# A change to a kernel

A Trainium2 kernel in Tile for eight cores. Each change is traced through the code before it is run; then its result is given, and at the end why.

## The reference

~~~python
import jax, jax.numpy as jnp
from jax import lax
import numpy as np
D_MODEL = 2048
BATCH = 1
SEQ = 256
DEPTH = 1
MIX_WIDTH = D_MODEL
POOL_WIDTH = D_MODEL // 2
POOL_WINDOWS = (2, 4, 8, 16)
N_POOL_GROUPS = len(POOL_WINDOWS)
POOL_GROUP_DIM = POOL_WIDTH // N_POOL_GROUPS
HGRN_WIDTH = MIX_WIDTH - POOL_WIDTH
HGRN_EXPAND = 128
HGRN_HEADS = HGRN_WIDTH // HGRN_EXPAND
HGRN_HEAD_I = HGRN_WIDTH // HGRN_HEADS
HGRN_QK = HGRN_HEADS * HGRN_EXPAND
IN_WIDTH = POOL_WIDTH + 2 * HGRN_QK + 2 * HGRN_WIDTH
CHUNK = 64
D_FF = 5632
N_MOD = 9
EPS = 1e-6
kernel_name = "hybrid_pool_hgrn2_macaron_adaln"
def rmsnorm(x, w):
    xf = x.astype(jnp.float32)
    y = xf * lax.rsqrt(jnp.mean(xf * xf, axis=-1, keepdims=True) + EPS)
    return (y * w.astype(jnp.float32)).astype(x.dtype)
def modulate(h, shift, scale):
    return h * (1.0 + scale[:, None, :]) + shift[:, None, :]
def swiglu(h, w_gate, w_up, w_down):
    return (jax.nn.silu(h @ w_gate) * (h @ w_up)) @ w_down
def causal_multiscale_pool(u):
    B, S, G, Cg = u.shape
    uf = u.astype(jnp.float32)
    wmax = max(POOL_WINDOWS)
    cs = jnp.cumsum(uf, axis=1)
    csp = jnp.pad(cs, ((0, 0), (wmax, 0), (0, 0), (0, 0)))
    t = jnp.arange(S)
    means = []
    for g, w in enumerate(POOL_WINDOWS):
        win = csp[:, wmax:, g] - csp[:, wmax - w:wmax - w + S, g]
        cnt = jnp.minimum(t + 1, w).astype(jnp.float32)
        means.append(win / cnt[None, :, None])
    mean = jnp.stack(means, axis=2)
    return (mean - uf).astype(u.dtype)
def hgrn2_chunk_scan(q, k, v, logf):
    B, S, H, Dk = q.shape
    Dv = v.shape[-1]
    N = S // CHUNK
    def to_chunks(a):
        return a.reshape(B, N, CHUNK, H, a.shape[-1]).transpose(1, 0, 3, 2, 4)
    qc, kc, vc, gc = to_chunks(q), to_chunks(k), to_chunks(v), to_chunks(logf)
    causal = jnp.tril(jnp.ones((CHUNK, CHUNK), dtype=bool))
    def step(s_prev, inp):
        qb, kb, vb, gb = inp
        b = jnp.cumsum(gb, axis=2)
        diff = b[:, :, :, None, :] - b[:, :, None, :, :]
        decay = jnp.exp(jnp.where(causal[:, :, None], diff, -jnp.inf))
        attn = jnp.einsum('bhtd,bhsd,bhtsd->bhts', qb, kb, decay)
        o = (jnp.einsum('bhts,bhsv->bhtv', attn, vb)
             + jnp.einsum('bhtd,bhdv->bhtv', qb * jnp.exp(b), s_prev))
        b_last = b[:, :, -1:, :]
        s_new = (jnp.exp(b_last[:, :, 0, :])[..., None] * s_prev
                 + jnp.einsum('bhsd,bhsv->bhdv', kb * jnp.exp(b_last - b), vb))
        return s_new, o
    s0 = jnp.zeros((B, H, Dk, Dv), jnp.float32)
    _, o = lax.scan(step, s0, (qc, kc, vc, gc))
    return o.transpose(1, 0, 3, 2, 4).reshape(B, S, H, Dv)
def setup_float32(seed: int = 0) -> dict:
    key = jax.random.key(0)
    ks = jax.random.split(key, 20)
    L, D = DEPTH, D_MODEL
    nrm = jax.random.normal
    return {
        "x": nrm(ks[0], (BATCH, SEQ, D), jnp.float32),
        "c": nrm(ks[1], (BATCH, D), jnp.float32),
        "w_ada": nrm(ks[2], (L, D, N_MOD * D), jnp.float32) * (0.5 * D ** -0.5),
        "b_ada": nrm(ks[3], (L, N_MOD * D), jnp.float32) * 0.01,
        "norm1_w": 1.0 + 0.02 * nrm(ks[4], (L, D), jnp.float32),
        "ffn1_gate": nrm(ks[5], (L, D, D_FF), jnp.float32) * D ** -0.5,
        "ffn1_up": nrm(ks[6], (L, D, D_FF), jnp.float32) * D ** -0.5,
        "ffn1_down": nrm(ks[7], (L, D_FF, D), jnp.float32) * D_FF ** -0.5,
        "norm2_w": 1.0 + 0.02 * nrm(ks[8], (L, D), jnp.float32),
        "w_in": nrm(ks[9], (L, D, IN_WIDTH), jnp.float32) * D ** -0.5,
        "pool_w": nrm(ks[10], (L, N_POOL_GROUPS, POOL_GROUP_DIM, POOL_GROUP_DIM), jnp.float32) * POOL_GROUP_DIM ** -0.5,
        "pool_scale": 1.0 + 0.1 * nrm(ks[11], (L, POOL_WIDTH), jnp.float32),
        "lb_logits": 0.1 * nrm(ks[12], (L + 1, HGRN_QK), jnp.float32),
        "gnorm_w": 1.0 + 0.02 * nrm(ks[13], (L, HGRN_HEAD_I), jnp.float32),
        "w_out": nrm(ks[14], (L, MIX_WIDTH, D), jnp.float32) * MIX_WIDTH ** -0.5,
        "norm3_w": 1.0 + 0.02 * nrm(ks[15], (L, D), jnp.float32),
        "ffn2_gate": nrm(ks[16], (L, D, D_FF), jnp.float32) * D ** -0.5,
        "ffn2_up": nrm(ks[17], (L, D, D_FF), jnp.float32) * D ** -0.5,
        "ffn2_down": nrm(ks[18], (L, D_FF, D), jnp.float32) * D_FF ** -0.5,
        "final_norm_w": 1.0 + 0.02 * nrm(ks[19], (D,), jnp.float32),
    }
def reference_float32(x, c, w_ada, b_ada, norm1_w, ffn1_gate, ffn1_up, ffn1_down, norm2_w, w_in,
              pool_w, pool_scale, lb_logits, gnorm_w, w_out, norm3_w, ffn2_gate, ffn2_up,
              ffn2_down, final_norm_w):
    B, S, _ = x.shape
    p = jax.nn.softmax(lb_logits.astype(jnp.float32), axis=0)
    lb_all = jnp.cumsum(p, axis=0) - p[0]
    c_act = jax.nn.silu(c)
    splits = [POOL_WIDTH, POOL_WIDTH + HGRN_QK, POOL_WIDTH + 2 * HGRN_QK,
              POOL_WIDTH + 2 * HGRN_QK + HGRN_WIDTH]
    for l in range(DEPTH):
        mod = c_act @ w_ada[l] + b_ada[l]
        sh1, sc1, g1, sh2, sc2, g2, sh3, sc3, g3 = jnp.split(mod, N_MOD, axis=-1)
        h = modulate(rmsnorm(x, norm1_w[l]), sh1, sc1)
        x = x + 0.5 * g1[:, None, :] * swiglu(h, ffn1_gate[l], ffn1_up[l], ffn1_down[l])
        h = modulate(rmsnorm(x, norm2_w[l]), sh2, sc2)
        z = h @ w_in[l]
        zp, zq, zf, zi, zg = jnp.split(z, splits, axis=-1)
        u = zp.reshape(B, S, N_POOL_GROUPS, POOL_GROUP_DIM)
        pooled = causal_multiscale_pool(u)
        y_pool = (jnp.einsum('bsgc,gcd->bsgd', pooled, pool_w[l]).reshape(B, S, POOL_WIDTH)
                  * pool_scale[l])
        lb = lb_all[l + 1]
        forget = lb + (1.0 - lb) * jax.nn.sigmoid(zf.astype(jnp.float32))
        qh = jax.nn.silu(zq.astype(jnp.float32)).reshape(B, S, HGRN_HEADS, HGRN_EXPAND)
        kh = (1.0 - forget).reshape(B, S, HGRN_HEADS, HGRN_EXPAND)
        gh = jnp.log(forget).reshape(B, S, HGRN_HEADS, HGRN_EXPAND)
        vh = zi.astype(jnp.float32).reshape(B, S, HGRN_HEADS, HGRN_HEAD_I)
        o = hgrn2_chunk_scan(qh, kh, vh, gh)
        o = rmsnorm(o, gnorm_w[l]) * jax.nn.silu(
            zg.astype(jnp.float32).reshape(B, S, HGRN_HEADS, HGRN_HEAD_I))
        y_hgrn = o.reshape(B, S, HGRN_WIDTH).astype(x.dtype)
        mix = jnp.concatenate([y_pool.astype(x.dtype), y_hgrn], axis=-1) @ w_out[l]
        x = x + g2[:, None, :] * mix
        h = modulate(rmsnorm(x, norm3_w[l]), sh3, sc3)
        x = x + 0.5 * g3[:, None, :] * swiglu(h, ffn2_gate[l], ffn2_up[l], ffn2_down[l])
    return rmsnorm(x, final_norm_w)
_drawn_inputs = setup_float32
def setup_float32(seed=0):
    import zlib
    import numpy as np
    out = dict(_drawn_inputs(seed))
    spreads = {}
    factors = {'b_ada': 5.355,
     'norm1_w': 8.0,
     'norm2_w': 8.0,
     'pool_scale': 9.099,
     'lb_logits': 8.0,
     'gnorm_w': 27.175,
     'norm3_w': 31.44,
     'final_norm_w': 25.599}
    for name, (base, spread) in spreads.items():
        noise = np.random.default_rng([zlib.crc32(name.encode()), seed]).standard_normal(out[name].shape)
        drawn = base * np.exp(spread * noise) if base else spread * noise
        out[name] = __import__('jax').numpy.asarray(drawn.astype(out[name].dtype))
    for name, factor in factors.items():
        out[name] = (out[name] * factor).astype(out[name].dtype)
    return out
def setup_inputs():
    return {k: jnp.asarray(v).astype(jnp.bfloat16) for k, v in setup_float32(0).items()}
def reference(**inputs):
    out = reference_float32(**{k: v.astype(jnp.float32) for k, v in inputs.items()})
    return jax.tree.map(lambda v: v.astype(jnp.bfloat16), out)
~~~

## The kernel

This version passes the check below. Parts that the changes do not touch are left out, as marked.

~~~python
from contextlib import ExitStack
import numpy as np
import ml_dtypes
import concourse.bass as bass
import concourse.tile as tile
from concourse import mybir
BF = mybir.dt.bfloat16
F32 = mybir.dt.float32
AF = mybir.ActivationFunctionType
OP = mybir.AluOpType
AX = mybir.AxisListType
G = [list(range(8))]
D = 2048
EPS = 1e-6
WINDOWS = (2, 4, 8, 16)
LO_LEVELS = (16, 8, 4, 2, 1)
# ... lines 17 to 35 left out
def _mask_table():
    p = np.arange(128) % 32
    t = np.arange(32)
    m = np.zeros((128, 6, 32), np.float32)
    for l, b in enumerate(LO_LEVELS):
# ... lines 41 to 53 stand in the diff
        if len(last) >= 3:
            tc.add_manual_dep(
                d.ins, last[-3].ins.name,
                mybir.DependencyInfo(mybir.DependencyClass.Sync, mybir.DependencyReason.DATA),
                reason="bulk loads stay few in flight")
        last.append(d)
        return d
    with tc.sbuf_pool(name="one", bufs=1) as one, tc.sbuf_pool(name="rot", bufs=2) as rot, \
            tc.sbuf_pool(name="ada", bufs=3) as adap, \
            tc.psum_pool(name="gu", bufs=6) as pgu, tc.psum_pool(name="mm", bufs=2) as pmm:
        def S(shape, dt, name):
            return one.tile(shape, dt, name=name)
        wbuf = S([128, 16 * 1408], BF, "wbuf")
        gu1 = gu2 = wbuf[:].rearrange("p (k f) -> p k f", k=16)
        wi = wbuf[:, 12288:].rearrange("p (k j f) -> p k j f", k=16, j=5)
        stage = ExitStack()
        cur = [stage.enter_context(tc.sbuf_pool(name="first", bufs=1))]
        def L(shape, dt, name):
            return cur[0].tile(shape, dt, name=name)
        def next_stage(name):
# ... lines 74 to 103 stand in the diff
        nc.vector.memset(onesf[:], 1.0)
        epsc = S([128, 1], F32, "epsc")
        nc.vector.memset(epsc[:], EPS)
        act = S([128, 6, 256], BF, "act")
# ... lines 108 to 110 left out
        xT = S([128, 2, 256], F32, "xT")
        send = [S([128, 8, 256], BF, f"send{c}") for c in range(2)]
        rb = [S([128, 8, 256], BF, f"rb{c}") for c in range(2)]
        ub = [S([128, 8, 256], BF, f"ub{c}") for c in range(2)]
        mrecv = S([128, 8, 4], F32, "mrecv")
        shrecv = [S([128, 8, 2], F32, f"shrecv{i}") for i in range(2)]
        ssrecv = [S([128, 8, 2], F32, f"ssrecv{i}") for i in range(3)]
        mod = S([128, 9, 2], F32, "mod")
        cols = S([128, 47], F32, "cols")
        cact = S([128, 16], BF, "cact")
# ... lines 121 to 127 stand in the diff
            for c in range(2):
                for k in range(16):
# ... lines 130 to 141 stand in the diff
        nc.vector.reciprocal(out=ce[:], in_=ce[:])
        nc.vector.tensor_mul(out=cact[:], in0=ce[:], in1=cols[:, 0:16])
# ... lines 144 to 176 stand in the diff
                load(wd[:, k, :], src[64 + 128 * k:192 + 128 * k, :])
            load(wd[64:128, 5, :], src[0:64, :])
        def coll(n, shared):
            return tc.collective(replica_groups=G, shared_outs=[s[:] for s in shared], sems=n)
        def gather(cc, i, out, in_, pat="R p f -> S p R f"):
            inc = cc.remote_dma_broadcast_einops(out[:], in_, remote_sem=cc.sems[i], repeat=pat)
            cc.wait_inc(cc.sems[i], inc, acquire=[out[:]])
        def a2a(cc, i, out, in_):
            inc = cc.remote_dma_broadcast_einops(out[:], in_[:], remote_sem=cc.sems[i], rearrange="R p S f -> S p R f")
            cc.wait_inc(cc.sems[i], inc, acquire=[out[:]])
        wo = S([128, 3, D], BF, "wo")
        pw = S([128, 256], BF, "pw")
        def ffn_gu(w, rhs, evac, order):
            tiles = [pgu.tile([128, 2, 256], F32, name="gu") for _ in range(6)]
            def mm(i, kt, st, sp):
# ... lines 192 to 229 left out
        def tok_rstd(recv, name):
            rc = S([128, 2], F32, name)
            nc.vector.tensor_reduce(out=rc[:], in_=recv[:].rearrange("p r t -> p t r"), axis=AX.X, op=OP.add)
            rstd(rc[:], rc[:], 1.0 / D)
            return rc
        identf = S([128, 128], F32, "identf")
        nc.vector.tensor_copy(out=identf[:], in_=ident[:])
        def bcast_rows(rc, name):
            ps = pmm.tile([128, 512], F32, name="mm")
            for T in range(2):
                dg = rot.tile([128, 128], F32, name="dg")
                nc.vector.tensor_scalar_mul(out=dg[:], in0=identf[:], scalar1=rc[:, T:T + 1])
                nc.tensor.matmul(ps[:, 128 * T:128 * T + 128], lhsT=onesf[:], rhs=dg[:], start=True, stop=True)
            o = S([128, 256], F32, name)
            nc.scalar.copy(out=o[:], in_=ps[:, 0:256])
            return o
        half_g = S([128, 2, 2], F32, "half_g")
        amul = S([128, 3, 2], F32, "amul")
        def down(c):
            for q in range(4):
                ps = pgu.tile([128, 2, 256], F32, name="gu")
                for h in range(2):
                    kt = 2 * (2 * q + h) + c
                    for k in range(6):
                        nc.tensor.matmul(ps[:, h, :], lhsT=wd[:, k, 128 * kt:128 * kt + 128], rhs=act[:, k, :],
                                         start=h == 0 and k == 0, stop=h == 1 and k == 5, skip_group_check=True)
                eng = nc.vector.tensor_copy if q % 2 == 0 else nc.scalar.copy
                eng(out=send[c][:, 2 * q:2 * q + 2, :], in_=ps[:])
        with coll(7, [mrecv, shrecv[0]] + rb + ub + [ssrecv[0]]) as cc:
# ... lines 259 to 269 stand in the diff
                nc.vector.tensor_scalar(out=xnT[:, kt, :], in0=xnT[:, kt, :], scalar1=mrecv[:, r_, c_:c_ + 1],
# ... lines 271 to 276 stand in the diff
                    held.append(ps)
                    return
                lo = i - 1 if i else 5
                nc.scalar.activation(out=sg1[0:64, i, :], in_=ps[64:128, 0, :], func=AF.Silu)
                nc.scalar.activation(out=sg1[64:128, lo, :], in_=ps[0:64, 0, :], func=AF.Silu)
                nc.vector.tensor_mul(out=act[:, i, :], in0=ps[:, 1, :], in1=sg1[:, i, :])
# ... lines 283 to 301 stand in the diff
            load(pw[:], ins["pool_w"][0].rearrange("g c d -> (g c) d")[bass.ds(pid * 128, 128), :])
            ada_mm(3, wa[2])
            pss = pmm.tile([128, 512], F32, name="mm")
# ... lines 305 to 314 left out
        def sh_cols(recv, name):
            t = S([128, 16], BF, name)
            nc.vector.tensor_copy(out=t[:], in_=recv[:].rearrange("p r c -> p (r c)"))
            return t
# ... lines 319 to 484 stand in the diff
        pl = L([128, 256], BF, "pl")
        nc.scalar.copy(out=pl[:], in_=pp[:, 0:256])
        py = pmm.tile([128, 2, 256], F32, name="mm")
        for h in range(2):
            nc.tensor.matmul(py[:, h, :], lhsT=pw[:, 128 * h:128 * h + 128], rhs=pl[:], start=h == 0, stop=h == 1,
                             skip_group_check=True)
        yp = L([128, 2, 256], BF, "yp")
        for h in range(2):
            nc.scalar.mul(out=yp[:, h, :], in_=py[:, h, :], mul=cols[:, 45 + h:46 + h])
        with coll(6, rb + ub + [ssrecv[1], shrecv[1]]) as cc:
            wa = [ada_load(5), ada_load(7), ada_load(6)]
# ... lines 496 to 504 stand in the diff
                    for k, y in enumerate((yp[:, 0, :], yp[:, 1, :], yh[:])):
                        for h in range(2):
                            kt = 2 * (2 * q + h) + c
                            nc.tensor.matmul(ps[:, h, :], lhsT=wo[:, k, 128 * kt:128 * kt + 128], rhs=y,
                                             start=h == 0 and k == 0, stop=h == 1 and k == 2, skip_group_check=True)
# ... lines 510 to 517 stand in the diff
                u = rot.tile([128, 256], BF, name="u")
                nc.vector.tensor_scalar_mul(out=u[:], in0=xT[:, c, :], scalar1=amul[:, 2, c:c + 1])
                gather(cc, 2 + c, ub[c], u[:])
# ... lines 521 to 524 left out
        psb3 = pmm.tile([128, 512], F32, name="mm")
# ... lines 526 to 532 left out
        rb3 = bcast_rows(rc3, "rb3")
        sg2 = L([128, 6, 256], BF, "sg")
        gmix = L([128, 256], F32, "gmix")
        def evac2(i, ps):
# ... lines 537 to 545 left out
            nc.scalar.activation(out=sg2[64:128, lo, :], in_=gf[0:64, 0, :], func=AF.Silu, bias=bg[0:64, :])
            nc.vector.scalar_tensor_tensor(out=act[:, i, :], in0=gf[:, 1, :], scalar=b3[:, 2 * i + 1:2 * i + 2],
                                           in1=sg2[:, i, :], op0=OP.add, op1=OP.mult)
# ... lines 549 to 557 stand in the diff
            for c in range(2):
                down(c)
                a2a(cc, c, rb[c], send[c])
            pss = pmm.tile([128, 512], F32, name="mm")
# ... lines 562 to 568 stand in the diff
                yt = rot.tile([128, 256], BF, name="yt")
                nc.vector.tensor_copy(out=yt[:], in_=pt[:])
                gather(cc, 2 + c, ub[c], yt[:])
                sumsq_mm(c, pss)
            send_ss(cc, 4, pss, ssrecv[2])
        rc4 = tok_rstd(ssrecv[2], "rc4")
        of = L([128, 2, 8, 2, 128], BF, "of")
# ... lines 576 to 582 stand in the diff
            nc.sync.dma_start(out=outs[0][0, 128 * T:128 * T + 128, :],
                              in_=of[:, T].rearrange("p r c d -> p (r c d)"))
        stage.close()
~~~

## The check

Each version is built for the chip and then run in the instruction-level simulator with its race detector on. The run must end, and the outputs must be finite and agree with the reference within bounds. A version can fail by a data race, a semaphore race, a deadlock, NaN or inf, wrong values, a read of memory that it has not written, or a refusal by the build. The simulator fills memory that was never written with NaN and refuses most reads of bytes that still belong to an earlier tile. Tile gives a tile its slot at its first write; tiles of one tag take their slots in the order in which the code first writes them, while other ready work may be reordered; a deadlock over slots is found when the kernel is built. The race detector takes semaphore waits and drains, with what follows from them, as order. Queue order serves between TensorE's matmuls and transposes, except in the row-tile case below; on another engine it does not order a compute instruction's write after an earlier compute instruction's read, whatever the distance. It also counts as data races, when nothing orders them, two engines on one PSUM bank and 32-partition quadrant, reads included; two matmuls from different row tiles of one tiling mode into one bank and quadrant; and two Pool instructions in which different Q7 cores both read or both write the same 16 partitions, the cores being counted from each operand's start partition. A wait on an engine's compute instruction covers its earlier compute instructions. Most reads of SBUF or PSUM bytes last written under another tensor's name are refused, padding included.

## Change 1, to the kernel above

~~~diff
--- before.py
+++ after.py
@@ -41,13 +41,44 @@
         same = (p[:, None] // (2 * b)) == (t[None, :] // (2 * b))
         m[:, l] = same & ((p[:, None] % (2 * b)) < b) & ((t[None, :] % (2 * b)) >= b)
     m[:, 5] = p[:, None] == t[None, :]
-    return m
+    return m.astype(ml_dtypes.bfloat16), (np.arange(128)[:, None] // 32 == np.arange(128)[None, :] // 32).astype(ml_dtypes.bfloat16)
+def _decay_table():
+    cols = []
+    def level(B):
+        q, k = [], []
+        for t in range(128):
+            base = t // (2 * B) * 2 * B
+            m = base + B - 1
+            v = np.zeros(128, np.float32)
+            if t > m:
+                v[m + 1:t + 1] = 1
+                q.append(v)
+            else:
+                v[t + 1:m + 1] = 1
+                k.append(v)
+        cols.extend(q + k)
+    for B in LO_LEVELS:
+        level(B)
+    for B in (64, 32):
+        level(B)
+    for t in range(128):
+        v = np.zeros(128, np.float32)
+        v[t + 1:] = 1
+        cols.append(v)
+    for t in range(128):
+        v = np.zeros(128, np.float32)
+        v[:t + 1] = 1
+        cols.append(v)
+    return np.stack(cols, 1).astype(ml_dtypes.bfloat16)
 def kernel(tc, ins, outs):
     nc = tc.nc
     pid = nc.partition_id()
     t_ident = nc.inline_tensor(np.eye(128, dtype=ml_dtypes.bfloat16), name="c_ident")
     t_pool = nc.inline_tensor(_pool_table(), name="c_pool")
-    t_mask = nc.inline_tensor(_mask_table(), name="c_mask")
+    masks = _mask_table()
+    t_mask = nc.inline_tensor(masks[0], name="c_mask")
+    t_bmask = nc.inline_tensor(masks[1], name="c_bmask")
+    t_decay = nc.inline_tensor(_decay_table(), name="c_decay")
     last = []
     def load(out, in_):
         d = nc.sync.dma_start(out=out, in_=in_)
@@ -74,30 +105,37 @@
             stage.close()
             cur[0] = stage.enter_context(tc.sbuf_pool(name=name, bufs=1, reuse_waits="tile"))
         ident = S([128, 128], BF, "ident")
-        sm = L([47, 128], BF, "sm")
-        nc.scalar.dma_start(out=ident[:], in_=t_ident[:, :])
-        nc.scalar.dma_start(out=sm[0:16, :], in_=ins["c"][0].rearrange("(a b) -> a b", b=128))
+        sma = L([36, 128], BF, "sma")
+        smb = L([11, 128], BF, "smb")
+        x_in = ins["x"][0]
+        xt = L([128, 2, D], BF, "xt")
+        for T in range(2):
+            load(xt[:, T, :], x_in[128 * T:128 * T + 128, :])
         own = lambda ap: ap[bass.ds(pid * 256, 256)].rearrange("(a b) -> a b", b=128)
         bada = ins["b_ada"][0].rearrange("(j f) -> j f", j=9)
+        nc.scalar.dma_start(out=sma[0:16, :], in_=ins["c"][0].rearrange("(a b) -> a b", b=128))
+        nc.scalar.dma_start(out=ident[:], in_=t_ident[:, :])
         for c in range(2):
-            nc.scalar.dma_start(out=sm[24 + 9 * c:33 + 9 * c, :], in_=bada[:, bass.ds(pid * 256 + 128 * c, 128)])
-        nc.scalar.dma_start(out=sm[16:18, :], in_=own(ins["norm1_w"][0]))
-        x_in = ins["x"][0]
-        xt = L([128, 2, D], BF, "xt")
-        for T in range(2):
-            load(xt[:, T, :], x_in[128 * T:128 * T + 128, :])
+            nc.scalar.dma_start(out=sma[16 + 9 * c:25 + 9 * c, :], in_=bada[:, bass.ds(pid * 256 + 128 * c, 128)])
+        nc.scalar.dma_start(out=sma[34:36, :], in_=own(ins["norm1_w"][0]))
+        mask = S([128, 6, 32], BF, "mask")
+        bmask = S([128, 128], BF, "bmask")
+        ptab = S([128, 2, 256], BF, "ptab")
+        decay = S([128, 1152], BF, "decay")
         xo = L([128, 2, 256], BF, "xo")
-        nc.scalar.dma_start(out=xo[:], in_=x_in[:, bass.ds(pid * 256, 256)].rearrange("(a p) d -> p a d", p=128))
-        nc.scalar.dma_start(out=sm[18:20, :], in_=own(ins["norm2_w"][0]))
-        nc.scalar.dma_start(out=sm[20:22, :], in_=own(ins["norm3_w"][0]))
-        nc.scalar.dma_start(out=sm[22:24, :], in_=own(ins["final_norm_w"]))
-        nc.scalar.dma_start(out=sm[42:43, :], in_=ins["gnorm_w"][:, :])
-        nc.scalar.dma_start(out=sm[43:45, :], in_=ins["lb_logits"][:, bass.ds(pid * 128, 128)])
-        nc.scalar.dma_start(out=sm[45:47, :], in_=ins["pool_scale"][0, bass.ds((pid // 2) * 256, 256)].rearrange("(a b) -> a b", b=128))
-        mask = S([128, 6, 32], F32, "mask")
-        nc.scalar.dma_start(out=mask[:], in_=t_mask[:, :, :])
-        ptab = S([128, 2, 256], BF, "ptab")
-        nc.scalar.dma_start(out=ptab[:], in_=t_pool[bass.ds(pid // 2, 1), :, :].rearrange("o (a p) t -> p (o a) t", p=128))
+        def late_smalls():
+            sy = nc.sync.dma_start
+            sy(out=xo[:], in_=x_in[:, bass.ds(pid * 256, 256)].rearrange("(a p) d -> p a d", p=128))
+            sy(out=smb[0:2, :], in_=own(ins["norm2_w"][0]))
+            sy(out=smb[2:4, :], in_=own(ins["norm3_w"][0]))
+            sy(out=smb[4:6, :], in_=own(ins["final_norm_w"]))
+            sy(out=smb[6:7, :], in_=ins["gnorm_w"][:, :])
+            sy(out=smb[7:9, :], in_=ins["lb_logits"][:, bass.ds(pid * 128, 128)])
+            sy(out=smb[9:11, :], in_=ins["pool_scale"][0, bass.ds((pid // 2) * 256, 256)].rearrange("(a b) -> a b", b=128))
+            sy(out=mask[:], in_=t_mask[:, :, :])
+            sy(out=bmask[:], in_=t_bmask[:, :])
+            sy(out=ptab[:], in_=t_pool[bass.ds(pid // 2, 1), :, :].rearrange("o (a p) t -> p (o a) t", p=128))
+            sy(out=decay[:], in_=t_decay[:, :])
         ones = S([128, 128], BF, "ones")
         nc.vector.memset(ones[:], 1.0)
         onesf = S([128, 128], F32, "onesf")
@@ -121,7 +159,9 @@
         w_ada = ins["w_ada"][0]
         def ada_load(j):
             w = adap.tile([128, 16, 256], BF, name="wada")
-            load(w[:], w_ada[:, bass.ds(pid * 256 + j * D, 256)].rearrange("(k p) f -> p k f", p=128))
+            src = w_ada[:, bass.ds(pid * 256 + j * D, 256)].rearrange("(k p) f -> p k f", p=128)
+            for h in range(2):
+                load(w[:, 8 * h:8 * h + 8, :], src[:, 8 * h:8 * h + 8, :])
             return w
         def ada_mm(j, w):
             ps = pmm.tile([128, 512], F32, name="mm")
@@ -130,12 +170,12 @@
                     nc.tensor.matmul(ps[:, c:c + 1], lhsT=w[:, k, 128 * c:128 * c + 128], rhs=cact[:, k:k + 1],
                                      start=k == 0, stop=k == 15)
             for c in range(2):
-                b = 24 + 9 * c + j
+                b = 16 + 9 * c + j
                 nc.vector.tensor_add(out=mod[:, j, c:c + 1], in0=ps[:, c:c + 1], in1=cols[:, b:b + 1])
         wa = [ada_load(1), ada_load(0)]
         pst = pmm.tile([128, 1024], BF, name="mm")
-        nc.tensor.transpose(pst[:, 0:47], sm[:], ident[0:47, 0:47])
-        nc.vector.tensor_copy(out=cols[:], in_=pst[:, 0:47])
+        nc.tensor.transpose(pst[:, 0:36], sma[:], ident[0:36, 0:36])
+        nc.vector.tensor_copy(out=cols[:, 0:36], in_=pst[:, 0:36])
         ce = L([128, 16], F32, "ce")
         nc.scalar.activation(out=ce[:], in_=cols[:, 0:16], func=AF.Exp, scale=-1.0)
         nc.vector.tensor_scalar_add(out=ce[:], in0=ce[:], scalar1=1.0)
@@ -144,33 +184,35 @@
         def rstd(out, ms, scale):
             nc.scalar.activation(out=out, in_=ms, func=AF.Ln, scale=scale, bias=epsc[:])
             nc.scalar.activation(out=out, in_=out, func=AF.Exp, scale=-0.5)
-        junk = L([128, D], BF, "junk")
+        def preload(func, after):
+            d = rot.tile([128, 1], F32, name="tbl")
+            p0 = 0 if after.shape[0] == 128 else 64
+            nc.scalar.activation(out=d[p0:p0 + after.shape[0], :], in_=after, func=func, scale=0.0)
         ss0 = L([128, 2], F32, "ss0")
+        junk = L([128, 2, D], BF, "junk")
+        nc.scalar.activation(out=junk[:, 0, :], in_=xt[:, 0, :], func=AF.Square, accum_out=ss0[:, 0:1])
+        nc.vector.scalar_tensor_tensor(out=junk[:, 1, :], in0=xt[:, 1, :], scalar=1.0, in1=xt[:, 1, :],
+                                       op0=OP.mult, op1=OP.mult, accum_out=ss0[:, 1:2])
         xnT = L([128, 16, 256], BF, "xnT")
         for T in range(2):
-            nc.scalar.activation(out=junk[:], in_=xt[:, T, :], func=AF.Square, accum_out=ss0[:, T:T + 1])
             rstd(ss0[:, T:T + 1], ss0[:, T:T + 1], 1.0 / D)
             nc.vector.tensor_scalar_mul(out=xt[:, T, :], in0=xt[:, T, :], scalar1=ss0[:, T:T + 1])
         for q in range(4):
             ps = pgu.tile([128, 4, 256], BF, name="gu")
-            for k in range(4):
-                for T in range(2):
+            for T in range(2):
+                for k in range(4):
                     kt = 4 * q + k
                     nc.tensor.transpose(ps[:, k, 128 * T:128 * T + 128], xt[:, T, 128 * kt:128 * kt + 128], ident[:])
-            eng = nc.vector.tensor_copy if q % 2 == 0 else nc.scalar.copy
+            eng = nc.scalar.copy if q % 2 == 0 else nc.vector.tensor_copy
             eng(out=xnT[:, 4 * q:4 * q + 4, :], in_=ps[:])
-        pso = pgu.tile([128, 2, 256], BF, name="gu")
-        for c in range(2):
-            for T in range(2):
-                nc.tensor.transpose(pso[:, c, 128 * T:128 * T + 128], xo[:, T, 128 * c:128 * c + 128], ident[:])
-        nc.vector.tensor_copy(out=xT[:], in_=pso[:])
         def load_gu(w, gname, uname):
             for half in range(2):
                 for par in range(2):
-                    ks = slice(8 * half + par, 8 * half + par + 7, 2)
-                    for gi, nm in enumerate((gname, uname)):
-                        src = ins[nm][0].rearrange("(k p) f -> p k f", p=128)
-                        load(w[:, ks, 704 * gi:704 * gi + 704], src[:, ks, :])
+                    for e in range(2):
+                        ks = slice(8 * half + 4 * e + par, 8 * half + 4 * e + par + 3, 2)
+                        for gi, nm in enumerate((gname, uname)):
+                            src = ins[nm][0].rearrange("(k p) f -> p k f", p=128)
+                            load(w[:, ks, 704 * gi:704 * gi + 704], src[:, ks, :])
         def load_down(nm):
             src = ins[nm][0]
             for k in range(5):
@@ -259,11 +301,12 @@
             for j, w in zip((1, 0), wa):
                 ada_mm(j, w)
             msend = S([128, 4], F32, "msend")
-            nc.vector.scalar_tensor_tensor(out=msend[:, 0:2], in0=mod[:, 1, :], scalar=1.0, in1=cols[:, 16:18],
+            nc.vector.scalar_tensor_tensor(out=msend[:, 0:2], in0=mod[:, 1, :], scalar=1.0, in1=cols[:, 34:36],
                                            op0=OP.add, op1=OP.mult)
             nc.vector.tensor_copy(out=msend[:, 2:4], in_=mod[:, 0, :])
             gather(cc, 0, mrecv, msend[:])
             load_gu(gu1, "ffn1_gate", "ffn1_up")
+            late_smalls()
             load_down("ffn1_down")
             for kt in [0, 2, 4, 6, 1, 3, 5, 7, 8, 10, 12, 14, 9, 11, 13, 15]:
                 r_, c_ = kt // 2, kt % 2
@@ -271,6 +314,7 @@
                                         scalar2=mrecv[:, r_, 2 + c_:3 + c_], op0=OP.mult, op1=OP.add)
             sg1 = L([128, 6, 256], BF, "sg")
             held = []
+            preload(AF.Silu, xnT[:, 15, 0:1])
             def evac1(i, ps):
                 if i == 5:
                     nc.scalar.activation(out=sg1[64:128, 4, :], in_=ps[0:64, 0, :], func=AF.Silu)
@@ -283,19 +327,30 @@
                 if i == 0:
                     nc.vector.tensor_mul(out=act[64:128, 5, :], in0=held[0][64:128, 0, :], in1=sg1[64:128, 5, :])
             ffn_gu(gu1, lambda kt: xnT[:, kt, :], evac1, ORDER)
+            preload(AF.Exp, act[64:128, 5, 0:1])
+            pst2 = pmm.tile([128, 1024], BF, name="mm")
+            nc.tensor.transpose(pst2[:, 0:11], smb[:], ident[0:11, 0:11])
+            nc.vector.tensor_copy(out=cols[:, 36:47], in_=pst2[:, 0:11])
+            pso = pmm.tile([128, 2, 256], BF, name="mm")
+            for c in range(2):
+                for T in range(2):
+                    nc.tensor.transpose(pso[:, c, 128 * T:128 * T + 128], xo[:, T, 128 * c:128 * c + 128], ident[:])
+            nc.vector.tensor_copy(out=xT[:], in_=pso[:])
             wa = [ada_load(2), ada_load(4), ada_load(3)]
             ada_mm(2, wa[0])
             nc.vector.tensor_scalar_mul(out=half_g[:, 0, :], in0=mod[:, 2, :], scalar1=0.5)
             ada_mm(4, wa[1])
-            nc.vector.scalar_tensor_tensor(out=amul[:, 1, :], in0=mod[:, 4, :], scalar=1.0, in1=cols[:, 18:20],
+            nc.vector.scalar_tensor_tensor(out=amul[:, 1, :], in0=mod[:, 4, :], scalar=1.0, in1=cols[:, 36:38],
                                            op0=OP.add, op1=OP.mult)
             down(0)
             a2a(cc, 1, rb[0], send[0])
             down(1)
             a2a(cc, 2, rb[1], send[1])
             w_in = ins["w_in"][0]
-            for slot, j in enumerate((0, 3, 1, 2, 4)):
-                load(wi[:, :, slot, :], w_in[:, bass.ds(pid * 128 + j * 1024, 128)].rearrange("(k p) f -> p k f", p=128))
+            for h in range(2):
+                for slot, j in enumerate((0, 3, 2, 1, 4)):
+                    src = w_in[:, bass.ds(pid * 128 + j * 1024, 128)].rearrange("(k p) f -> p k f", p=128)
+                    load(wi[:, 8 * h:8 * h + 8, slot, :], src[:, 8 * h:8 * h + 8, :])
             w_out = ins["w_out"][0]
             load(wo[:, 0:2, :], w_out[bass.ds((pid // 2) * 256, 256), :].rearrange("(k p) f -> p k f", p=128))
             load(wo[:, 2, :], w_out[bass.ds(pid * 128 + 1024, 128), :])
@@ -319,166 +374,182 @@
         sh2 = sh_cols(shrecv[0], "sh2c")
         sh2b = L([128, 16, 128], BF, "sh2b")
         nc.vector.tensor_copy(out=sh2b[:], in_=sh2[:].unsqueeze(2).broadcast_to([128, 16, 128]))
-        bcm = L([128, 3], F32, "bcm")
+        bcm = L([128, 2], F32, "bcm")
         psb = pmm.tile([128, 512], F32, name="mm")
-        for i in range(3):
+        for i in range(2):
             for k in range(16):
-                nc.tensor.matmul(psb[:, i:i + 1], lhsT=wi[:, k, 2 + i, :], rhs=sh2[:, k:k + 1], start=k == 0, stop=k == 15)
-        nc.vector.tensor_copy(out=bcm[:], in_=psb[:, 0:3])
-        btm = L([128, 256], F32, "btm")
+                nc.tensor.matmul(psb[:, i:i + 1], lhsT=wi[:, k, 3 + i, :], rhs=sh2[:, k:k + 1], start=k == 0, stop=k == 15)
+        nc.vector.tensor_copy(out=bcm[:], in_=psb[:, 0:2])
+        btm = L([128, 384], F32, "btm")
         psb2 = pmm.tile([128, 512], F32, name="mm")
         for k in range(16):
-            nc.tensor.matmul(psb2[:, 0:256], lhsT=sh2b[:, k, :], rhs=wi[:, k, 0:2, :],
-                             start=k == 0, stop=k == 15)
-        nc.vector.tensor_copy(out=btm[:], in_=psb2[:, 0:256])
-        lbt = L([128, 4], F32, "lbt")
+            nc.tensor.matmul(psb2[:, 0:384], lhsT=sh2b[:, k, :], rhs=wi[:, k, 0:3, :], start=k == 0, stop=k == 15)
+        nc.vector.tensor_copy(out=btm[:], in_=psb2[:, 0:384])
+        nbc = L([128, 2], F32, "nbc")
+        nc.vector.tensor_scalar_mul(out=nbc[:], in0=bcm[:], scalar1=-1.0)
+        lbt = L([128, 2], F32, "lbt")
         nc.vector.tensor_sub(out=lbt[:, 0:1], in0=cols[:, 43:44], in1=cols[:, 44:45])
         nc.scalar.activation(out=lbt[:, 0:1], in_=lbt[:, 0:1], func=AF.Exp)
         nc.vector.tensor_scalar_add(out=lbt[:, 0:1], in0=lbt[:, 0:1], scalar1=1.0)
         nc.vector.reciprocal(out=lbt[:, 0:1], in_=lbt[:, 0:1])
         nc.vector.tensor_scalar_max(out=lbt[:, 0:1], in0=lbt[:, 0:1], scalar1=1e-18)
-        nc.vector.tensor_scalar(out=lbt[:, 1:2], in0=lbt[:, 0:1], scalar1=-1.0, scalar2=1.0, op0=OP.mult, op1=OP.add)
-        nbc = L([128, 3], F32, "nbc")
-        nc.vector.tensor_scalar_mul(out=nbc[:], in0=bcm[:], scalar1=-1.0)
-        zt = [pgu.tile([128, 2, 256], F32, name="gu") for _ in range(3)]
-        def zmm(i, kt, st, sp):
-            uk = ub[kt % 2][:, kt // 2, :]
-            if i == 0:
-                for T in range(2):
-                    nc.tensor.matmul(zt[0][:, T, :], lhsT=uk[:, 128 * T:128 * T + 128],
-                                     rhs=wi[:, kt, 0:2, :],
-                                     start=st and T == 0, stop=sp and T == 1, skip_group_check=True)
-            elif i == 1:
-                for h in range(2):
-                    nc.tensor.matmul(zt[1][:, h, :], lhsT=wi[:, kt, 2 + h, :], rhs=uk,
-                                     start=st and h == 0, stop=sp and h == 1, skip_group_check=True)
-            else:
-                nc.tensor.matmul(zt[2][:, 0, :], lhsT=wi[:, kt, 4, :], rhs=uk, start=st, stop=sp, skip_group_check=True)
-        for kt in range(0, 16, 2):
-            for i in range(3):
-                zmm(i, kt, kt == 0, False)
-        for i in (1, 0, 2):
-            for kt in range(1, 16, 2):
-                zmm(i, kt, False, kt == 15)
-        rc2 = tok_rstd(ssrecv[0], "rc2")
-        rb2 = bcast_rows(rc2, "rb2")
-        zf = L([128, 256], F32, "zf")
-        nc.vector.tensor_mul(out=zf[:], in0=zt[1][:, 1, :], in1=rb2[:])
-        zq = L([128, 256], F32, "zq")
-        nc.vector.tensor_mul(out=zq[:], in0=zt[1][:, 0, :], in1=rb2[:])
-        ef = L([128, 256], F32, "ef")
-        nc.scalar.activation(out=ef[:], in_=zf[:], func=AF.Exp, scale=-1.0, bias=nbc[:, 1:2])
-        nc.vector.tensor_scalar_add(out=ef[:], in0=ef[:], scalar1=1.0)
-        sf = L([128, 256], F32, "sf")
-        nc.vector.reciprocal(out=sf[:], in_=ef[:])
-        lf = L([128, 256], F32, "lf")
-        nc.scalar.activation(out=lf[:], in_=sf[:], func=AF.Ln, scale=lbt[:, 1:2], bias=lbt[:, 0:1])
-        onesr = L([128, 256], F32, "onesr")
-        nc.gpsimd.memset(onesr[:], 1.0)
-        bb = L([128, 256], F32, "bb")
-        nc.vector.tensor_tensor_scan(out=bb[:], data0=onesr[:], data1=lf[:], initial=0.0, op0=OP.mult, op1=OP.add)
-        nlb = L([128, 1], F32, "nlb")
-        nc.vector.tensor_scalar_mul(out=nlb[:], in0=lbt[:, 1:2], scalar1=-1.0)
-        kk = L([128, 256], BF, "kk")
-        nc.vector.tensor_scalar(out=kk[:], in0=sf[:], scalar1=nlb[:], scalar2=lbt[:, 1:2], op0=OP.mult, op1=OP.add)
-        def silu_exp(z, bcol, ncol, name):
-            e = L([128, 256], F32, name + "e")
-            nc.scalar.activation(out=e[:], in_=z[:], func=AF.Exp, scale=-1.0, bias=ncol)
-            nc.vector.tensor_scalar_add(out=e[:], in0=e[:], scalar1=1.0)
-            nc.vector.reciprocal(out=e[:], in_=e[:])
-            o = L([128, 256], BF, name)
-            nc.vector.scalar_tensor_tensor(out=o[:], in0=z[:], scalar=bcol, in1=e[:], op0=OP.add, op1=OP.mult)
-            return o
-        qq = silu_exp(zq, bcm[:, 0:1], nbc[:, 0:1], "qq")
-        zg = L([128, 256], F32, "zg")
-        nc.vector.tensor_mul(out=zg[:], in0=zt[2][:, 0, :], in1=rb2[:])
-        gg = silu_exp(zg, bcm[:, 2:3], nbc[:, 2:3], "gg")
-        zpi = L([128, 2, 256], BF, "zpi")
-        for T in range(2):
-            nc.vector.scalar_tensor_tensor(out=zpi[:, T, :], in0=zt[0][:, T, :], scalar=rc2[:, T:T + 1], in1=btm[:],
-                                           op0=OP.mult, op1=OP.add)
-        dq = L([128, 8, 128], F32, "dq")
-        dk = L([128, 8, 128], F32, "dk")
-        eq = L([128, 8, 128], BF, "eq")
-        ek = L([128, 8, 128], BF, "ek")
-        levels = (128, 64, 32) + LO_LEVELS
-        for l, B in enumerate(levels):
-            nj = 128 // B
-            bv = bb[:].rearrange("p (j h b) -> p j h b", h=2, b=B)
-            ref = bv[:, :, 0, B - 1:B].broadcast_to([128, nj, B])
-            dv = lambda t: t[:, l, :].rearrange("p (j b) -> p j b", b=B)
-            nc.vector.tensor_sub(out=dv(dq), in0=bv[:, :, 1, :], in1=ref)
-            nc.gpsimd.tensor_sub(out=dv(dk), in0=ref, in1=bv[:, :, 0, :])
-        for a, b in ((0, 4), (4, 8)):
-            nc.scalar.activation(out=eq[:, a:b, :], in_=dq[:, a:b, :], func=AF.Exp)
-            nc.scalar.activation(out=ek[:, a:b, :], in_=dk[:, a:b, :], func=AF.Exp)
-        yqh = L([128, 3, 128], BF, "yqh")
-        ykh = L([128, 3, 128], BF, "ykh")
+        dgl = L([128, 128], F32, "dgl")
+        nc.vector.tensor_scalar_mul(out=dgl[:], in0=identf[:], scalar1=lbt[:, 0:1])
+        psl = pmm.tile([128, 512], F32, name="mm")
+        nc.tensor.matmul(psl[:, 0:128], lhsT=onesf[:], rhs=dgl[:], start=True, stop=True)
+        lbb = L([128, 2, 128], F32, "lbb")
+        omb = L([128, 2, 128], F32, "omb")
+        for T in range(2):
+            nc.vector.tensor_copy(out=lbb[:, T, :], in_=psl[:, 0:128])
+            nc.vector.tensor_scalar(out=omb[:, T, :], in0=psl[:, 0:128], scalar1=-1.0, scalar2=1.0, op0=OP.mult, op1=OP.add)
         yql = L([128, 5, 256], BF, "yql")
         ykl = L([128, 5, 256], BF, "ykl")
         nc.gpsimd.memset(yql[:], 0.0)
         nc.gpsimd.memset(ykl[:], 0.0)
         AT = L([128, 2, 128], BF, "AT")
         nc.gpsimd.memset(AT[:], 0.0)
-        for l, B in enumerate(levels):
-            h = lambda t: t[:].rearrange("p (j h b) -> p j h b", h=2, b=B)
-            e = lambda t: t[:, l, :].rearrange("p (j b) -> p j b", b=B)
-            if l < 3:
-                nc.vector.tensor_mul(out=yqh[:, l, :].rearrange("p (j b) -> p j b", b=B), in0=h(qq)[:, :, 1, :], in1=e(eq))
-                nc.vector.tensor_mul(out=ykh[:, l, :].rearrange("p (j b) -> p j b", b=B), in0=h(kk)[:, :, 0, :], in1=e(ek))
+        zt = [pgu.tile([128, 512], F32, name="gu") for _ in range(3)]
+        def zmm(i, kt, st, sp):
+            uk = ub[kt % 2][:, kt // 2, :]
+            if i < 2:
+                nc.tensor.matmul(zt[i][:, 0:384], lhsT=uk[:, 128 * i:128 * i + 128], rhs=wi[:, kt, 0:3, :],
+                                 start=st, stop=sp, skip_group_check=True)
             else:
-                o = lambda t: t[:, l - 3, :].rearrange("p (j h b) -> p j h b", h=2, b=B)
-                nc.vector.tensor_mul(out=o(yql)[:, :, 1, :], in0=h(qq)[:, :, 1, :], in1=e(eq))
-                nc.vector.tensor_mul(out=o(ykl)[:, :, 0, :], in0=h(kk)[:, :, 0, :], in1=e(ek))
-        p0 = pgu.tile([128, 512], F32, name="gu")
-        nc.tensor.matmul(p0[:, 0:128], lhsT=ykh[:, 0, :], rhs=yqh[:, 0, :], start=True, stop=True)
-        p1 = pgu.tile([128, 2, 64], F32, name="gu")
-        for T in range(2):
-            nc.tensor.matmul(p1[0:64, T, :], lhsT=ykh[:, 1, 64 * T:64 * T + 64], rhs=yqh[:, 1, 64 * T:64 * T + 64],
-                             start=True, stop=True)
-        p2 = pgu.tile([128, 2, 32], F32, name="gu")
-        for j in range(4):
-            po = 64 * (j % 2)
-            nc.tensor.matmul(p2[po:po + 32, j // 2, :], lhsT=ykh[:, 2, 32 * j:32 * j + 32], rhs=yqh[:, 2, 32 * j:32 * j + 32],
-                             start=True, stop=True, tile_position=(0, po))
+                for h in range(2):
+                    nc.tensor.matmul(zt[2][:, 256 * h:256 * h + 256], lhsT=wi[:, kt, 3 + h, :], rhs=uk,
+                                     start=st and h == 0, stop=sp and h == 1, skip_group_check=True)
+        for kt in range(0, 16, 2):
+            for i in range(3):
+                zmm(i, kt, kt == 0, False)
+        rc2 = tok_rstd(ssrecv[0], "rc2")
+        for i in range(2):
+            for kt in range(1, 16, 2):
+                zmm(i, kt, False, kt == 15)
+        rb2 = bcast_rows(rc2, "rb2")
+        for kt in range(1, 16, 2):
+            zmm(2, kt, False, kt == 15)
+        zf = L([128, 2, 128], F32, "zf")
+        for T in range(2):
+            nc.vector.scalar_tensor_tensor(out=zf[:, T, :], in0=zt[T][:, 256:384], scalar=rc2[:, T:T + 1],
+                                           in1=btm[:, 256:384], op0=OP.mult, op1=OP.add)
+        sf = L([128, 2, 128], F32, "sf")
+        nc.scalar.activation(out=sf[:], in_=zf[:], func=AF.Exp, scale=-1.0)
+        nc.vector.tensor_scalar_add(out=sf[:], in0=sf[:], scalar1=1.0)
+        nc.vector.reciprocal(out=sf[:], in_=sf[:])
+        yf = L([128, 2, 128], F32, "yf")
+        nc.vector.tensor_mul(out=yf[:], in0=sf[:], in1=omb[:])
+        fl = L([128, 2, 128], F32, "fl")
+        nc.vector.tensor_add(out=fl[:], in0=yf[:], in1=lbb[:])
+        lf = L([128, 2, 128], BF, "lf")
+        nc.scalar.activation(out=lf[:], in_=fl[:], func=AF.Ln)
+        ktk = L([128, 2, 128], BF, "ktk")
+        nc.gpsimd.tensor_sub(out=ktk[:], in0=omb[:], in1=yf[:])
+        E = L([128, 2, 1024], BF, "E")
+        for h in range(2):
+            for T in range(2):
+                dps = pgu.tile([128, 512], F32, name="gu")
+                if h == 0:
+                    nc.tensor.matmul(dps[:], lhsT=lf[:, T, :], rhs=decay[:, 0:512], start=True, stop=True)
+                elif T == 0:
+                    nc.tensor.matmul(dps[:], lhsT=lf[:, T, :], rhs=decay[:, 512:1024], start=True, stop=True)
+                else:
+                    nc.tensor.matmul(dps[:, 0:384], lhsT=lf[:, T, :], rhs=decay[:, 512:896], start=True, stop=True)
+                    nc.tensor.matmul(dps[:, 384:512], lhsT=lf[:, T, :], rhs=decay[:, 1024:1152], start=True, stop=True)
+                nc.scalar.activation(out=E[:, T, 512 * h:512 * h + 512], in_=dps[:], func=AF.Exp)
+        pk = pmm.tile([128, 2, 256], BF, name="mm")
+        for T in range(2):
+            nc.tensor.transpose(pk[:, 0, 128 * T:128 * T + 128], ktk[:, T, :], ident[:])
+        kk = L([128, 256], BF, "kk")
+        nc.vector.tensor_copy(out=kk[:], in_=pk[:, 0, :])
+        def silu_exp(h, name):
+            z = L([128, 256], F32, name + "z")
+            nc.vector.tensor_mul(out=z[:], in0=zt[2][:, 256 * h:256 * h + 256], in1=rb2[:])
+            e = L([128, 256], F32, name + "e")
+            nc.scalar.activation(out=e[:], in_=z[:], func=AF.Exp, scale=-1.0, bias=nbc[:, h:h + 1])
+            nc.vector.tensor_scalar_add(out=e[:], in0=e[:], scalar1=1.0)
+            nc.vector.reciprocal(out=e[:], in_=e[:])
+            o = L([128, 256], BF, name)
+            nc.vector.scalar_tensor_tensor(out=o[:], in0=z[:], scalar=bcm[:, h:h + 1], in1=e[:], op0=OP.add, op1=OP.mult)
+            return o
+        qq = silu_exp(0, "qq")
+        yqh = L([128, 3, 128], BF, "yqh")
+        ykh = L([128, 3, 128], BF, "ykh")
+        def emul(l, B, isk, eng):
+            src = (kk if isk else qq)[:]
+            hb = 0 if isk else 1
+            if B == 128:
+                out = (ykh if isk else yqh)[:, 0, :]
+                eng(out=out, in0=src[:, 128 * hb:128 * hb + 128], in1=E[:, 0 if isk else 1, 896:1024])
+                return
+            off = 128 * l + (64 if isk else 0)
+            e = E[:, :, off:off + 64].rearrange("p t (j b) -> p t j b", b=B)
+            sv = src.rearrange("p (t j h b) -> p t j h b", t=2, h=2, b=B)[:, :, :, hb, :]
+            if l < 5:
+                out = (ykl if isk else yql)[:, l, :].rearrange("p (t j h b) -> p t j h b", t=2, h=2, b=B)[:, :, :, hb, :]
+            else:
+                out = (ykh if isk else yqh)[:, l - 4, :].rearrange("p (t j b) -> p t j b", t=2, b=B)
+            eng(out=out, in0=sv, in1=e)
+        for l, B in enumerate(LO_LEVELS + (64, 32, 128)):
+            emul(l, B, False, nc.vector.tensor_mul)
+            emul(l, B, True, nc.gpsimd.tensor_mul if l % 2 == 1 else nc.vector.tensor_mul)
         pd = pmm.tile([128, 2, 6, 32], F32, name="mm")
-        for l in range(6):
+        for l in (5, 0, 1, 2, 3, 4):
             for jj in range(8):
                 po = 32 * (jj % 4)
                 ts = slice(32 * jj, 32 * jj + 32)
                 lk = ykl[:, l, ts] if l < 5 else kk[:, ts]
                 rq = yql[:, l, ts] if l < 5 else qq[:, ts]
                 nc.tensor.matmul(pd[po:po + 32, jj // 4, l, :], lhsT=lk, rhs=rq, start=True, stop=True, tile_position=(0, po))
+        p2 = pgu.tile([128, 2, 32], F32, name="gu")
+        for j in range(4):
+            po = 64 * (j % 2)
+            nc.tensor.matmul(p2[po:po + 32, j // 2, :], lhsT=ykh[:, 2, 32 * j:32 * j + 32], rhs=yqh[:, 2, 32 * j:32 * j + 32],
+                             start=True, stop=True, tile_position=(0, po))
+        p1 = pgu.tile([128, 2, 64], F32, name="gu")
+        for T in range(2):
+            nc.tensor.matmul(p1[0:64, T, :], lhsT=ykh[:, 1, 64 * T:64 * T + 64], rhs=yqh[:, 1, 64 * T:64 * T + 64],
+                             start=True, stop=True)
+        p0 = pgu.tile([128, 512], F32, name="gu")
+        nc.tensor.matmul(p0[:, 0:128], lhsT=ykh[:, 0, :], rhs=yqh[:, 0, :], start=True, stop=True)
+        md = L([128, 2, 6, 32], BF, "md")
+        nc.vector.tensor_mul(out=md[:], in0=pd[:], in1=mask[:].unsqueeze(1).broadcast_to([128, 2, 6, 32]))
+        for po in (0, 64):
+            nc.scalar.copy(out=AT[po:po + 32, :, po + 32:po + 64], in_=p2[po:po + 32, :, :])
+        nc.scalar.copy(out=AT[0:64, :, 64:128], in_=p1[0:64, :, :])
         a01 = L([128, 128], BF, "a01")
         nc.scalar.copy(out=a01[:], in_=p0[:, 0:128])
-        nc.scalar.copy(out=AT[0:64, :, 64:128], in_=p1[0:64, :, :])
-        for po in (0, 64):
-            nc.scalar.copy(out=AT[po:po + 32, :, po + 32:po + 64], in_=p2[po:po + 32, :, :])
-        md = L([128, 2, 6, 32], F32, "md")
-        for T in range(2):
-            nc.vector.tensor_mul(out=md[:, T, :, :], in0=pd[:, T, :, :], in1=mask[:])
         mr = L([128, 2, 32], BF, "mr")
         with nc.allow_low_precision("scores are bf16 matmul operands"):
             nc.vector.tensor_reduce(out=mr[:], in_=md[:].rearrange("p a l t -> p a t l"), axis=AX.X, op=OP.add)
-        for g in range(4):
-            sl = slice(32 * g, 32 * g + 32)
-            nc.vector.tensor_copy(out=AT[sl, :, sl], in_=mr[sl, :, :])
+        ad = L([128, 2, 4, 32], BF, "ad")
+        nc.vector.tensor_mul(out=ad[:], in0=mr[:].unsqueeze(2).broadcast_to([128, 2, 4, 32]),
+                             in1=bmask[:].rearrange("p (g t) -> p g t", g=4).unsqueeze(1).broadcast_to([128, 2, 4, 32]))
+        zpi = L([128, 2, 256], BF, "zpi")
+        for T in range(2):
+            nc.vector.scalar_tensor_tensor(out=zpi[:, T, :], in0=zt[T][:, 0:256], scalar=rc2[:, T:T + 1], in1=btm[:, 0:256],
+                                           op0=OP.mult, op1=OP.add)
+        gg = silu_exp(1, "gg")
+        ggw = L([128, 256], BF, "ggw")
+        nc.vector.tensor_scalar_mul(out=ggw[:], in0=gg[:], scalar1=cols[:, 42:43])
         po_ = pgu.tile([128, 512], F32, name="gu")
         v = lambda T: zpi[:, T, 128:256]
-        nc.tensor.matmul(po_[:, 0:128], lhsT=v(0), rhs=AT[:, 0, :], start=True, stop=True)
+        adv = lambda T: ad[:, T].rearrange("p g t -> p (g t)")
+        nc.tensor.matmul(po_[:, 0:128], lhsT=v(0), rhs=AT[:, 0, :], start=True, stop=False)
+        nc.tensor.matmul(po_[:, 0:128], lhsT=v(0), rhs=adv(0), start=False, stop=True)
         nc.tensor.matmul(po_[:, 128:256], lhsT=v(0), rhs=a01[:], start=True, stop=False)
-        nc.tensor.matmul(po_[:, 128:256], lhsT=v(1), rhs=AT[:, 1, :], start=False, stop=True)
+        nc.tensor.matmul(po_[:, 128:256], lhsT=v(1), rhs=AT[:, 1, :], start=False, stop=False)
+        nc.tensor.matmul(po_[:, 128:256], lhsT=v(1), rhs=adv(1), start=False, stop=True)
         sqo = L([128, 256], BF, "sqo")
         nc.scalar.activation(out=sqo[:], in_=po_[:, 0:256], func=AF.Square)
+        og = L([128, 256], F32, "og")
+        nc.vector.tensor_mul(out=og[:], in0=po_[:, 0:256], in1=ggw[:])
         psn = pmm.tile([128, 512], F32, name="mm")
         nc.tensor.matmul(psn[:, 0:256], lhsT=ones[:], rhs=sqo[:], start=True, stop=True)
         ro = L([128, 256], F32, "ro")
         nc.scalar.activation(out=ro[:], in_=psn[:, 0:256], func=AF.Ln, scale=1.0 / 128, bias=epsc[:])
         nc.scalar.activation(out=ro[:], in_=ro[:], func=AF.Exp, scale=-0.5)
-        on = L([128, 256], F32, "on")
-        nc.vector.tensor_mul(out=on[:], in0=po_[:, 0:256], in1=ro[:])
         yh = L([128, 256], BF, "yh")
-        nc.vector.scalar_tensor_tensor(out=yh[:], in0=on[:], scalar=cols[:, 42:43], in1=gg[:], op0=OP.mult, op1=OP.mult)
+        nc.vector.tensor_mul(out=yh[:], in0=og[:], in1=ro[:])
         pp = pmm.tile([128, 512], F32, name="mm")
         nc.tensor.matmul(pp[:, 0:256], lhsT=zpi[:, 0, 0:128], rhs=ptab[:, 0, :], start=True, stop=False)
         nc.tensor.matmul(pp[:, 0:256], lhsT=zpi[:, 1, 0:128], rhs=ptab[:, 1, :], start=False, stop=True)
@@ -496,9 +567,11 @@
             load_gu(gu2, "ffn2_gate", "ffn2_up")
             ada_mm(5, wa[0])
             ada_mm(7, wa[1])
-            nc.vector.scalar_tensor_tensor(out=amul[:, 2, :], in0=mod[:, 7, :], scalar=1.0, in1=cols[:, 20:22],
+            nc.vector.scalar_tensor_tensor(out=amul[:, 2, :], in0=mod[:, 7, :], scalar=1.0, in1=cols[:, 38:40],
                                            op0=OP.add, op1=OP.mult)
             ada_mm(6, wa[2])
+            gather(cc, 5, shrecv[1], mod[:, 6, :])
+            sh3 = sh_cols(shrecv[1], "sh3c")
             for c in range(2):
                 for q in range(4):
                     ps = pgu.tile([128, 2, 256], F32, name="gu")
@@ -510,8 +583,6 @@
                     eng = nc.vector.tensor_copy if q % 2 == 0 else nc.scalar.copy
                     eng(out=send[c][:, 2 * q:2 * q + 2, :], in_=ps[:])
                 a2a(cc, c, rb[c], send[c])
-            gather(cc, 5, shrecv[1], mod[:, 6, :])
-            sh3 = sh_cols(shrecv[1], "sh3c")
             pss = pmm.tile([128, 512], F32, name="mm")
             for c in range(2):
                 reduce_slot(c, mod[:, 5, c:c + 1])
@@ -549,9 +620,11 @@
             if i == 0:
                 nc.vector.scalar_tensor_tensor(out=act[64:128, 5, :], in0=gmix[64:128, :], scalar=b3[64:128, 10:11],
                                                in1=sg2[64:128, 5, :], op0=OP.add, op1=OP.mult)
+        load_down("ffn2_down")
         wa8 = ada_load(8)
-        load_down("ffn2_down")
+        preload(AF.Silu, rb3[:, 0:1])
         ffn_gu(gu2, lambda kt: ub[kt % 2][:, kt // 2, :], evac2, ORDER)
+        preload(AF.Exp, act[64:128, 5, 0:1])
         ada_mm(8, wa8)
         nc.vector.tensor_scalar_mul(out=half_g[:, 1, :], in0=mod[:, 8, :], scalar1=0.5)
         with coll(5, rb + ub + [ssrecv[2]]) as cc:
@@ -562,7 +635,7 @@
             for c in range(2):
                 reduce_slot(c, half_g[:, 1, c:c + 1])
                 u = rot.tile([128, 256], BF, name="u")
-                nc.vector.tensor_scalar_mul(out=u[:], in0=xT[:, c, :], scalar1=cols[:, 22 + c:23 + c])
+                nc.vector.tensor_scalar_mul(out=u[:], in0=xT[:, c, :], scalar1=cols[:, 40 + c:41 + c])
                 pt = pgu.tile([128, 256], BF, name="gu")
                 for T in range(2):
                     nc.tensor.transpose(pt[:, 128 * T:128 * T + 128], u[:, 128 * T:128 * T + 128], ident[:])
@@ -576,7 +649,7 @@
         for T in range(2):
             for c in range(2):
                 src = ub[c][:].rearrange("p r (t d) -> p r t d", t=2)[:, :, T, :]
-                if c == 0:
+                if T + c < 2:
                     nc.vector.tensor_scalar_mul(out=of[:, T, :, c, :], in0=src, scalar1=rc4[:, T:T + 1])
                 else:
                     nc.scalar.mul(out=of[:, T, :, c, :], in_=src, mul=rc4[:, T:T + 1])
~~~

### Trace

1. Hunks in order.
 - Tables: mask becomes bf16. A 128x128 block mask `bmask` and a 128x1152 `decay` table are added.
 - `sm` splits into `sma` [36,128] and `smb` [11,128]. `late_smalls` puts ten DMAs on `nc.sync`.
 - `ada_load` becomes two loads. The `cols` indices are renumbered and `cols` is filled in two parts.
 - `preload` adds dummy activations (rot tag "tbl"). The row-1 square sum moves to VectorE, and `junk` doubles.
 - The `xo` transposes move after `ffn_gu` into tag "mm". `load_gu` is split in two.
 - w_in slots are reordered. The mixer is rewritten (`zt`, `lf`, `E`, `emul`, `ad`).
 - `gather(cc, 5, ...)` moves up. `load_down("ffn2_down")` swaps with `ada_load(8)`. In the last loop one more multiply goes to VectorE.

2. Is every `cols` column the right one? `sma` rows: c at 0:16, b_ada at 16+9c..25+9c, norm1 at 34:36. The readers use `b = 16 + 9 * c + j` (largest 16+9+8=33) and `cols[:, 34:36]`. `smb` rows 0,2,4,6,7,9 become columns 36,38,40,42,43,45, since `cols[:, 36:47]` takes `pst2[:, 0:11]`. The readers are 36:38 (norm2), 38:40 (norm3), 40+c (final), 42 (gnorm), 43/44 (lb) and 45+h (pool scale). All agree. All 47 rows are loaded, 36 plus 11.

3. Is anything read before its late load? `late_smalls()` is written in the first collective, before `ffn_gu`. `smb` and `xo` are read after `ffn_gu`, and `mask`, `bmask`, `decay`, `ptab` in the mixer. `xT` is written from `pso` before `down(0)`; the printed readers of `xT` come later. Each tile is read under the name it was written under.

4. Loads. `load_gu` with half=0, e=0, par=0 gives slice(0,3,2) = 0,2; e=1 gives 4,6; the last is half=1, e=1, par=1: 13,15. All 16 k are covered. `ada_load` halves cover k 0:8 and 8:16. Three "wada" slots: loads 1,0,2 fill them, 4 needs the slot of 1 (read by `ada_mm(1)` earlier), and 8 needs the slot of 5, read by `ada_mm(5, wa[0])`. The w_in and gate loads wait on matmuls whose inputs were issued earlier on the sync queue. No cycle appears.

5. Is `preload` legal? `xnT[:, 15, 0:1]` has 128 partitions, so p0=0. `act[64:128, 5, 0:1]` has 64, so p0=64 and output and input both start at 64. The input is written by the i==0 branch of the evacuation. With scale 0 the result is finite, and nothing reads it.

6. Square sums. ScalarE writes `ss0[:, 0:1]` and `junk[:, 0, :]`; VectorE writes `ss0[:, 1:2]` and `junk[:, 1, :]`: disjoint. 1.0*x*x with an accumulator output is meant as the same sum. The Trainium skill's VectorE page speaks of ops that also write out their accumulator, but does not say that `scalar_tensor_tensor` takes this argument. This stays a small open risk.

7. Slots of w_in: (0,3,2,1,4) puts pool, i, f in 0:3 and q, g in 3,4. `zt[0]`, `zt[1]` are tokens by [pool|v|f], 384 fp32 = 1536 B, within one bank. `zt[2]` holds q and g at 0:256 and 256:512, 2048 B. `bcm` uses slots 3+i (q, g), and `btm` covers 0:3. Then `zf` takes 256:384 and `zpi` 0:256 with the matching `btm` slices. For `zt[2]`, only h=0 at kt=0 has start; h=1 finds its bits clear and overwrites, then accumulates.

8. Forget gate. `lbt` is p[1], `omb` = 1-lb, forget = omb*s+lb, k = omb-omb*s = 1-forget. All match the reference. `dgl` with `onesf` spreads lb over token rows. `lf` in bf16 has relative error near 0.2 to 0.4 percent; where the decayed sum is large the exponential is already small, so the effect stays modest.

9. Decay columns. Levels 16,8,4,2,1,64,32 take 7*128=896 columns, then 128 suffix and 128 prefix columns make 1152. E for h=1: T=0 takes 512:1024, ending with the suffix table; T=1 takes 512:896 and 1024:1152, the prefix. `emul` uses off=128*l, q at +0 and k at +64, as `cols.extend(q + k)` stores them. For l=0, B=16: j=64/16=4, source "(t j h b)" = 2*4*2*16=256. For l=4, B=1: j=64. For l=6, B=32: j=2, output index 2. For B=128: k from tokens 0:128 with E[:,0], q from 128:256 with E[:,1]. The q factor sums m+1..t and the k factor s+1..m, giving b_t-b_s.

10. Operand shapes. `emul`, `md` and `ad` use at most three free dims per operand, which fits the three 3-D patterns that the skill's page on Vector operands gives. GpSimd takes `ktk` and the odd k products, all SBUF at partition 0, so each Q7 core keeps its own 16 partitions.

11. "gu" slots: `zt` holds three of six until `zpi` and `gg`. Four `dps`, then `p2`, `p1`, `p0` rotate through the other three: `dps` 4 waits for E of `dps` 1. `po_` waits for a copy out of `p2`, whose reads depend on nothing after `po_`. "mm" has two: `psb`, `psb2`, `psl`, `rb2`'s tile, `pk`, `pd`, `psn`, `pp`, `py`. Each is evacuated by work that needs no later tile.

12. Could `po_` lose a partial sum? Columns 0:128 get start with `AT`, then `adv(0)` without start; columns 128:256 then start and clear the bank's bits. If that start ran before `adv(0)`, the `adv(0)` result would overwrite. Both touch one PSUM tile in one bank, and Tile keeps TensorE pairs of one bank in queue order, so the printed order holds and the first group is complete by then.

13. Scores. `AT` keeps zeros on its 32-blocks; `p2` and `p1` fill the off-diagonal ones. `ad[p,a,g,t]` = mr*bmask puts the diagonal block in group p//32. Only one level is nonzero per pair, so bf16 `md` loses little; the reduce is inside `allow_low_precision`. `po_` is read by ScalarE and VectorE; the bank tracker orders them.

14. `gather(cc, 5, ...)` keeps its own semaphore: a2a uses 0 and 1, the u gathers 2 and 3, sums 4. `mod[:, 6, :]` is written by `ada_mm(6, wa[2])` just before. The send precedes its wait on every core, and every core runs this order. Last loop: T+c<2 covers three cases, scalar the fourth.

15. Space: `junk` +4 KiB, `decay` 2304 B, `E` 4 KiB, against removed fp32 `dq`, `dk` (8 KiB) and `eq`, `ek`. Growth is small.

16. No fault was found. The riskiest access is the split accumulation in `po_`, closed by the same-bank queue order with `start=False` on `adv(0)`. Left open are the accumulator argument of step 6 and bf16 `lf`. The forecast is a pass.

Verdict before the run: it passes the check (chance of passing: 79 in 100).

### Result

The version passed the check.

## Why change 1 passed

A near version produced NaN or inf:

~~~text
concourse.bass_interp.WorkerFailure: Worker process crashed during simulation: 1 (exit code 1), 2 (exit code 1), 3 (exit code 1), 4 (exit code 1), 5 (exit code 1), 6 (exit code 1), 7 (exit code 1), 8 (exit code 1)
Worker 1 raised bass_rust.NonfiniteError: dt.bfloat16@act_142_set+99584:[[1536, 64], [1, 1]]_acted has 2 nonfinite elements, 3.125%
(The other workers' errors are in this exception's `raised`, and on stderr.)
~~~

From that version to this one:

~~~diff
--- before.py
+++ after.py
@@ -188,5 +188,5 @@
             d = rot.tile([128, 1], F32, name="tbl")
             p0 = 0 if after.shape[0] == 128 else 64
-            nc.scalar.activation(out=d[p0:p0 + after.shape[0], :], in_=after, func=func)
+            nc.scalar.activation(out=d[p0:p0 + after.shape[0], :], in_=after, func=func, scale=0.0)
         ss0 = L([128, 2], F32, "ss0")
         junk = L([128, 2, D], BF, "junk")
~~~

The easiest place to break is `preload`, whose output nothing reads but whose arithmetic still runs. After each `ffn_gu` it takes `act[64:128, 5, 0:1]`, real gated products, through `AF.Exp`. Exp of a value above about 88.7 exceeds fp32. The line that keeps it right is `func=func, scale=0.0`: the Trainium skill's ScalarE page gives the instruction as `func(scale * in + bias)`, so any finite input becomes 0 and the result is 1.

The near version has the same call without `scale=0.0`, its only difference. Its message fits that operand: 64 elements with a step of 1536, which is 6 x 256, one row of `act`. The offset 99584 is 64 x 1536 + 1280, and 1280 is 5 x 256, so the access starts at partition 64, block 5, column 0. Two nonfinite values of 64 are the reported 3.125%. The message does not say which of the two Exp preloads it was; likely the first one to meet a large product. The rule that a nonfinite activation result stops the run, even when nothing reads it, comes from the message. Whether such a discarded infinity would matter on a chip is not run.

The trace in hindsight. The forecast was right. Step 5 decided it: "With scale 0 the result is finite, and nothing reads it" closes the risk that the near version met, though it does not say that Exp of the raw products would overflow. Step 16 named the accumulation in `po_` as the riskiest access instead; that concern holds as closed in step 12. One count is false: step 1 gives `late_smalls` ten DMAs, but the diff has eleven (`xo`, six into `smb`, `mask`, `bmask`, `ptab` and `decay`); the forecast does not rest on it. The pass settles, for the checker, the accumulator argument left open in step 6 and the bf16 `lf` of step 8. Step 11's slot turns rest on the order in which free slots are reused, a guess; the pass shows no deadlock, not that exact order.

To carry over. When a dummy activation is added to warm a function, check what the function gives on the real operand it reads, since a nonfinite result stops the run even if discarded; look for a scale of 0 on a finite input, with a function that is finite at 0, as Exp is.
